# A change to a kernel

A Trainium2 kernel in raw Bass. Each change is traced through the code before it is run; then its result is given, and at the end why.

## The inputs

From the reference program:

~~~python
D_MODEL = 1024
BATCH = 1
SEQ = 256
DEPTH = 2
N_MEM = 256
HEAD_DIM = 64
MIX_WIDTH = D_MODEL
MEM_HEADS = 4
MEM_WIDTH = MEM_HEADS * HEAD_DIM
MAIN_WIDTH = MIX_WIDTH - MEM_WIDTH
SB_HEADS = MAIN_WIDTH // HEAD_DIM
CONV_WIDTH = 3
D_FF = -(-8 * D_MODEL // (3 * 256)) * 256
N_A_LAYERS = DEPTH // 2
N_B_LAYERS = DEPTH - N_A_LAYERS
BLOCK_Q = 128
EPS = 1e-6
DEPTH_2 = 1
GRID_W = 64
CTX_LEN = 256
N_MOD = 6
SGU_WIDTH = 1024
SGU_CHUNK = 128
SGU_GROUPS = 8
SGU_GROUP_DIM = SGU_WIDTH // SGU_GROUPS
GLA_HEADS = 4
GLA_KEY_DIM = D_MODEL // 2
GLA_VAL_DIM = D_MODEL
GLA_HEAD_K = GLA_KEY_DIM // GLA_HEADS
GLA_HEAD_V = GLA_VAL_DIM // GLA_HEADS
GLA_RANK = 16
GLA_GATE_NORMALIZER = 16.0
GLA_CHUNK = 64
D_FF_2 = 2816
CONV_K = 3
IN_SPLITS = (SGU_WIDTH, SGU_WIDTH, GLA_KEY_DIM, GLA_VAL_DIM, D_MODEL, D_MODEL, GLA_KEY_DIM, GLA_VAL_DIM, 2 * GLA_RANK)
D_IN = sum(IN_SPLITS)
OFF_KVG = sum(IN_SPLITS[:6])
_drawn_inputs = setup_inputs
def setup_inputs(seed=0):
    out = dict(first_inputs(seed))
    for name, value in second_inputs(seed + 1).items():
        if name != "x":
            out[name + "_2"] = value
    return out
def setup_inputs(seed=0):
    import zlib
    import numpy as np
    out = dict(_drawn_inputs(seed))
    spreads = {}
    factors = {'kv_norm': 17.176,
     'ffn_norm': 3.302,
     'mem_norm': 8.0,
     'final_norm': 2.761,
     'ctx_2': 3.027,
     'c_ctx_2': 4.365,
     'b_ada_2': 5.273,
     'sgu_ln_g_2': 26.73,
     'sgu_ln_b_2': 200.0,
     'sgu_b_2': 13.506,
     'gla_w2_2': 3.039,
     'gla_b2_2': 8.0,
     'gla_norm_g_2': 15.176,
     'ffn_conv_b_2': 64.0,
     'norm2_g_2': 5.302}
    for name, (base, spread) in spreads.items():
        noise = np.random.default_rng([zlib.crc32(name.encode()), seed]).standard_normal(out[name].shape)
        drawn = base * np.exp(spread * noise) if base else spread * noise
        out[name] = __import__('jax').numpy.asarray(drawn.astype(out[name].dtype))
    for name, factor in factors.items():
        out[name] = (out[name] * factor).astype(out[name].dtype)
    return out
~~~

## The kernel

This version passes the check below. Parts that the changes do not touch are left out, as marked.

~~~python
from contextlib import ExitStack, contextmanager
import numpy as np
import concourse.bass as bass
from concourse import mybir
P = 128
D = 1024
KC = D // P
T = 256
TT = T // P
FF = 2816
FC = FF // P
HD = 64
MAIN = 768
MC = MAIN // P
SBH = MAIN // HD
MEMH = 4
NMOD = 48
GH = 4
GCH = 64
GN = T // GCH
ROWS, COLS = 4, 64
RANK = 16
EPS = 1e-6
RING = 4
F32 = mybir.dt.float32
F32R = mybir.dt.float32r
U32 = mybir.dt.uint32
ACT = mybir.ActivationFunctionType
ALU = mybir.AluOpType
AX = mybir.AxisListType.X
EN = mybir.EngineType
ENGINES = [EN.PE, EN.Activation, EN.DVE, EN.Pool, EN.SP]
FFN_SLOTS = 3 * FC
N_SLOTS = (2 * (2 + 2) + 20 + KC + FFN_SLOTS + 12 + KC + KC + FFN_SLOTS + NMOD + 13
           + 8 + 8 + 1 + 4 + 4 + 8 + 8 + 8 + 8 + 3 * KC + FFN_SLOTS)
VEC_PARTS = [("mem_norm", 8), ("mix0", 8), ("mix1", 8), ("kv", 8), ("ffn0", 8), ("ffn1", 8), ("final", 8),
             ("norm1", 8), ("norm2", 8), ("final2", 8), ("conv", 3 * MC), ("b_ada", NMOD),
             ("gla_b2", 2 * GH), ("gla_g", 8), ("fconv", 9 * FC), ("fconv_b", FC), ("c", 16)]
VEC_AT, VEC_N = {}, 0
for _name, _n in VEC_PARTS:
    VEC_AT[_name] = VEC_N
    VEC_N += _n
class Mark:
    def __init__(self, counter, n, loop):
        self.counter, self.n, self.loop = counter, n, loop
    def value(self):
        if self.loop is None:
            return self.n
        per = self.loop.per.get(self.counter, 0)
        if self.loop.open:
            return self.n + self.loop.i * per
        return self.n + (self.loop.count - 1) * per
class Counter:
    def __init__(self, sem):
        self.sem, self.n, self.loop = sem, 0, None
    def after(self, instruction):
        instruction.then_inc(self.sem, 1)
        self.n += 1
        return Mark(self, self.n, self.loop)
    def last(self):
        return Mark(self, self.n, self.loop)
class Loop:
    def __init__(self, i, count, per):
        self.i, self.count, self.per, self.open = i, count, per, True
def wait(engine, *marks):
    for m in marks:
        if m is not None:
            engine.wait_ge(m.counter.sem, m.value())
def build(nc, stream, vec, xT, memT, ctxT, sq_consts, masks, scan_mask, sgu_bc, sgu_wT, gla_w2, out):
    pe, act, dve, pool, sp = nc.tensor, nc.scalar, nc.vector, nc.gpsimd, nc.sync
    with ExitStack() as ctx:
        def sb(name, shape, dt=F32):
            return ctx.enter_context(nc.sbuf_tensor(name, shape, dt))
        def sem(name):
            return ctx.enter_context(nc.semaphore(name))
        raw = [sb(f"raw{r}", [P, D]) for r in range(RING)]
        w_hi = [sb(f"w_hi{r}", [P, D], F32R) for r in range(RING)]
        w_lo = [sb(f"w_lo{r}", [P, D], F32R) for r in range(RING)]
        X = sb("X", [P, KC, T])
        H = (sb("H_hi", [P, KC, T], F32R), sb("H_lo", [P, KC, T], F32R))
        Y = (sb("Y_hi", [P, KC, T], F32R), sb("Y_lo", [P, KC, T], F32R))
        SQ = sb("SQ", [P, KC, T])
        RS = sb("RS", [P, 2, T])
        G = (sb("G_hi", [P, T], F32R), sb("G_lo", [P, T], F32R))
        GF = sb("GF", [P, 2, T])
        consts = sb("consts", [P, 4, P])
        mask_sb = sb("mask_sb", [P, 3, P], U32)
        scan_m = sb("scan_m", [P, GH * T])
        V = sb("V", [P, VEC_N])
        MOD = sb("MOD", [P, NMOD, 2])
        GS = sb("GS", [P, 3, KC])
        CW = sb("CW", [P, KC, P], F32R)
        ROWS4 = sb("ROWS4", [4, 512])
        EPS_COL = sb("EPS_COL", [P, 1])[:]
        CSF = sb("CSF", [P, KC, 2])
        small = sb("small", [P, 64])
        W2 = sb("W2", [P, 512])
        LR = sb("LR", [P, T])
        ARENA = sb("ARENA", [P, 24832])
        def area(at, *shape):
            n = int(np.prod(shape))
            assert at + n <= 24832
            v = ARENA[:, at:at + n]
            if len(shape) == 1:
                return v
            names = "abc"[:len(shape)]
            return v.rearrange(f"p ({' '.join(names)}) -> p {' '.join(names)}",
                               **{names[i]: shape[i] for i in range(1, len(shape))})
        PS = ctx.enter_context(nc.psum_tensor("PS", [P, 8, 512], F32))
        loaded = [sem(f"loaded{r}") for r in range(RING)]
        s_mem, s_x, s_first, s_second = sem("mem_load"), sem("x_load"), sem("first_loads"), sem("second_loads")
        s_ctx, s_late = sem("ctx_load"), sem("sgu_loads")
        s_out = sem("stored")
        hi, lo, used = Counter(sem("split_hi")), Counter(sem("split_lo")), Counter(sem("slot_used"))
        cP, cA, cD, cG = (Counter(sem(f"{e}_steps")) for e in ("pe", "act", "dve", "pool"))
        counters = [hi, lo, used, cP, cA, cD, cG]
        @contextmanager
        def loop(count, slots, act_steps, dve_steps, pool_steps=0):
            per = {hi: slots, lo: slots, used: slots, cA: act_steps, cD: dve_steps,
                   cG: pool_steps}
            assert slots % RING == 0
            start = [c.n for c in counters]
            with nc.Fori(0, count, engines=ENGINES) as i:
                this = Loop(i, count, per)
                for c in counters:
                    c.loop = this
                yield i
            this.open = False
            for c, n in zip(counters, start):
                c.loop = None
                assert c.n - n == per.get(c, 0), (c.sem, c.n - n, per.get(c, 0))
                c.n = n + count * per.get(c, 0)
        def refill():
            n = hi.n
            if n >= N_SLOTS:
                return
            r, this = n % RING, hi.loop
            step = 0 if this is None else this.i * this.per[hi]
            if n >= RING:
                sp.wait_ge(lo.sem, step + (n - RING + 1))
            sp.dma_start(raw[r][:], stream[n] if this is None else
                         stream[bass.ds(step + n, 1)].rearrange("a p n -> (a p) n")).then_inc(loaded[r], 16)
            act.wait_ge(loaded[r], (0 if this is None else this.i * (16 * this.per[hi] // RING))
                        + 16 * (n // RING + 1))
            if n >= RING:
                act.wait_ge(used.sem, step + (n - RING + 1))
            m = hi.after(act.activation(w_hi[r][:], raw[r][:], ACT.Copy))
            wait(dve, m)
            lo.after(dve.tensor_tensor(w_lo[r][:], raw[r][:], w_hi[r][:], ALU.subtract))
        def slot():
            n = used.n
            pe.wait_ge(lo.sem, n + 1 + (0 if used.loop is None else used.loop.i * used.loop.per[used]))
            return n % RING
        free = {b: [] for b in range(8)}
        def claim(*banks):
            for b in banks:
                wait(pe, *free[b])
                free[b] = []
        def emptied(banks, *marks):
            for b in banks:
                free[b] = list(marks)
        def mm3(o, wh, wl, xh, xl, start, stop):
            pe.matmul(o, wh, xh, start=start, stop=False, skip_group_check=True)
            pe.matmul(o, wh, xl, start=False, stop=False, skip_group_check=True)
            return pe.matmul(o, wl, xh, start=False, stop=stop, skip_group_check=True)
        def mm(o, w, x, start=True, stop=True):
            return pe.matmul(o, w, x, start=start, stop=stop, skip_group_check=True)
        def tall_slot(o, h, ready=()):
            r = slot()
            for k in range(KC):
                if ready:
                    wait(pe, ready[k])
                w = slice(k * P, (k + 1) * P)
                last = mm3(o, w_hi[r][:, w], w_lo[r][:, w], h[0][:, k], h[1][:, k], k == 0, k == KC - 1)
            return used.after(last)
        def wide_slot(outs, h, width, part):
            r = slot()
            per = D // width
            for kk in range(per):
                k = part * per + kk
                w = slice(kk * width, (kk + 1) * width)
                for t, o in enumerate(outs):
                    tk = slice(t * P, (t + 1) * P)
                    mm(o, h[0][:, k, tk], w_hi[r][:, w], k == 0, False)
                    mm(o, h[1][:, k, tk], w_hi[r][:, w], False, False)
                    last = mm(o, h[0][:, k, tk], w_lo[r][:, w], False, k == KC - 1)
            return used.after(last)
        def gain(name, c):
            at = VEC_AT[name] + c
            return V[:, at:at + 1]
        def fence(*engines):
            for e in engines:
                wait(e, cA.last(), cD.last(), cG.last())
        def run(tasks):
            while tasks:
                try:
                    next(tasks[0])
                    return
                except StopIteration:
                    tasks.pop(0)
        def finish(tasks):
            while tasks:
                run(tasks)
        def project(count, h, evac, bg=None, ready=(), bg_steps=1, then=None):
            def one(i, straight):
                b = used.n % RING
                if straight:
                    claim(b)
                m = tall_slot(PS[:, b, 0:T], h, ready if straight and i == 0 else ())
                marks = evac(i, PS[:, b, 0:T], m)
                if straight:
                    emptied([b], *marks)
                if then and i == count - 1:
                    then(i)
                refill()
                if then and i != count - 1:
                    then(i)
            k0 = 0
            if count >= 2 * RING and bg is None and not ready and then is None:
                claim(0, 1, 2, 3)
                k0 = count // RING * RING
                with loop(count // RING, RING, *[RING * s for s in evac.steps]) as i:
                    for k in range(RING):
                        one(i * RING + k, False)
                emptied(range(4), cA.last(), cD.last())
            for k in range(k0, count):
                one(k, True)
                for _ in range(bg_steps):
                    run(bg)
        def project_tokens(width, h, dst, banks, bg=None, bg_steps=1):
            claim(*banks)
            for part in range(KC * width // D):
                m = wide_slot([PS[:, b, 0:width] for b in banks], h, width, part)
                if part == KC * width // D - 1:
                    wait(act, m)
                    m = cA.after(act.activation(dst, PS[:, banks[0]:banks[1] + 1, 0:width], ACT.Copy))
                    emptied(banks, m)
                refill()
                for _ in range(bg_steps):
                    run(bg)
            return m
        def at_chunk(buf, i):
            if type(i) is int:
                return buf[:, i]
            return buf[:, bass.ds(i, 1)].rearrange("p a t -> p (a t)")
        def copy_out(buf, before=None):
            def evac(i, o, m):
                wait(act, m, before)
                return [cA.after(act.activation(at_chunk(buf, i), o, ACT.Copy))]
            evac.steps = (1, 0)
            return evac
        def split(src, dst, ready, shift=None, low=None):
            wait(act, ready)
            if shift is None:
                a = cA.after(act.activation(dst[0], src, ACT.Copy))
                if low is not None:
                    wait(pool, a, ready)
                    return cG.after(pool.tensor_tensor(dst[1], src, dst[0], ALU.subtract))
                wait(dve, a, ready)
                return cD.after(dve.tensor_tensor(dst[1], src, dst[0], ALU.subtract))
            a = cA.after(act.activation(dst[0], src, ACT.Identity, bias=shift))
            wait(dve, a, ready)
            return cD.after(dve.scalar_tensor_tensor(dst[1], src, shift, dst[0], ALU.add, ALU.subtract))
        def power(dst, src, scale, m):
            wait(act, m)
            m = cA.after(act.activation(dst, src, ACT.Ln, bias=EPS_COL, scale=scale))
            wait(act, m)
            return cA.after(act.activation(dst, dst, ACT.Exp, scale=-0.5))
        def squares(src, ready, at=SQ):
            marks = []
            for c in range(0, KC, 2):
                wait(act, *(ready[c:c + 2] if type(ready) is list else [ready]))
                m = cA.after(act.activation(at[:, c:c + 2], src[:, c:c + 2], ACT.Square))
                marks += [m, m]
            return marks
        def sum_squares(marks, b=4, at=SQ):
            claim(b)
            for k in range(KC):
                wait(pe, marks[k])
                last = mm(PS[:, b, 0:T], ONES, at[:, k], k == 0, k == KC - 1)
            return cP.after(last)
        def inverse_rms(m, dst, b=4):
            m = power(dst, PS[:, b, 0:T], 1.0 / D, m)
            emptied([b], m)
            return m
        def apply_norm(src, g, rs, m_rs, dst, shift=None, via=SQ):
            wait(dve, m_rs)
            marks, outs = [], []
            for c in range(KC + 1):
                if c < KC:
                    marks.append(cD.after(dve.scalar_tensor_tensor(via[:, c], src[:, c], g(c), rs,
                                                                   ALU.mult, ALU.mult)))
                if c:
                    k = c - 1
                    outs.append(split(via[:, k], (dst[0][:, k], dst[1][:, k]), marks[k], shift and shift(k),
                                      low="pool" if shift is None and k % 2 else None))
                yield
            return outs
        def whole(task, refills=0):
            left = KC + 1 - refills
            while True:
                left -= 1
                if refills and -refills <= left < 0:
                    refill()
                try:
                    next(task)
                except StopIteration as e:
                    return e.value
        def silu_set():
            act.preload_act_table(ACT.Silu)
        def exp_set():
            act.preload_act_table_set("natural_log_exp_and_others")
        MEM = area(0, KC, T)
        n_second = 0
        sp.dma_start(V[:], vec).then_inc(s_first, 16)
        sp.dma_start(MEM, memT).then_inc(s_mem, 16)
        sp.dma_start(consts[:], sq_consts).then_inc(s_first, 16)
        for dst, src in ((mask_sb[:], masks), (scan_m[:], scan_mask), (W2[0:RANK, :], gla_w2[0]),
                         (W2[32:32 + RANK, :], gla_w2[1])):
            pool.dma_start(dst, src).then_inc(s_second, 16)
            n_second += 16
        IDENT, ONES, TRI, SEL = consts[:, 0], consts[:, 1], consts[:, 2], consts[0:4, 3, 0:2]
        m0 = cD.after(dve.memset(CW[:].bitcast(U32), 0))
        m1 = cD.after(dve.memset(EPS_COL, EPS))
        silu_set()
        for e in (pe, act, dve, pool):
            e.wait_ge(s_first, 2 * 16)
        cv = V[:, VEC_AT["c"]:VEC_AT["c"] + 16].rearrange("p (k b) -> p k b", b=2)
        m = cA.after(act.activation(CSF[:], cv, ACT.Silu))
        wait(act, m0, m1)
        m_cw = split(CSF[:], (CW[:, :, 0:2], CW[:, :, 2:4]), m)
        exp_set()
        act.wait_ge(s_mem, 16)
        sq = squares(MEM, None)
        for _ in range(RING):
            refill()
        sp.dma_start(X[:], xT).then_inc(s_x, 16)
        def modulation(g, rows=2, cols=3, held=False, bg=None):
            claim(rows)
            wait(pe, m_cw)
            for part in range(4):
                r = slot()
                for kk in range(2):
                    k = part * 2 + kk
                    w = slice(kk * 512, (kk + 1) * 512)
                    mm(PS[:, rows, :], CW[:, k], w_hi[r][:, w], k == 0, False)
                    last = mm(PS[:, rows, :], CW[:, k], w_lo[r][:, w], False, k == KC - 1)
                m = used.after(last)
                if not held:
                    refill()
                if part < 3:
                    run(bg)
            def turn():
                wait(act, m, *mod_read[-1:])
                a = cA.after(act.activation(ROWS4[0:4, :], PS[0:4, rows, :], ACT.Copy))
                emptied([rows], a)
                yield
                claim(cols)
                wait(pe, a)
                for i in range(4):
                    last = mm(PS[:, cols, 2 * i:2 * i + 2], ROWS4[0:4, i * P:(i + 1) * P], SEL, i == 0, True)
                t = cP.after(last)
                mod_read.append(t)
                wait(dve, t)
                at = VEC_AT["b_ada"] + 4 * g
                d = cD.after(dve.tensor_tensor(
                    MOD[:, 4 * g:4 * g + 4], PS[:, cols, 0:8].rearrange("p (c b) -> p c b", b=2),
                    V[:, at:at + 4].unsqueeze(2).to_broadcast([P, 4, 2]), ALU.add))
                emptied([cols], d)
                yield
            return turn()
        mod_read = []
        KM = [area(19712 + 512 * l, 2, T) for l in range(2)]
        VM = [area(20736 + 512 * l, TT, 256) for l in range(2)]
# ... lines 375 to 383 left out
        def first_norm():
            nonlocal h_ready
            wait(act, cD.last(), cG.last())
            act.wait_ge(s_x, 16)
            dve.wait_ge(s_x, 16)
            sq = squares(X, None)
            yield
            s = sum_squares(sq, 5)
            yield
            m_rs = inverse_rms(s, RS[:, 1], 5)
            yield
            h_ready = yield from apply_norm(X, lambda c: gain("mix0", c), RS[:, 1], m_rs, H)
        h_ready = None
        bg = [first_norm()]
        for l in range(2):
            project(2, Y, copy_out(KM[l]), bg, mem_ready if l == 0 else (), bg_steps=2)
            if l == 0:
                whole(turn)
            m_vm = project_tokens(256, Y, VM[l], (6, 7), bg, bg_steps=2)
        finish(bg)
        def memory_attention(q, l, EX, PT, ready, bs, os, dst):
            wait(pe, ready)
            claim(*bs)
# ... lines 407 to 463 left out
        y_ready = [None] * KC
        def down(ready, first=False, final=False):
            r = slot()
            wait(pe, ready)
            for c in range(KC):
                w = slice(c * P, (c + 1) * P)
                last = mm3(PS[:, 4 + c // 2, (c % 2) * T:(c % 2 + 1) * T], w_hi[r][:, w], w_lo[r][:, w],
                           G[0][:], G[1][:], first and c % 2 == 0, final)
            return used.after(last)
        def hidden(d, after_down=None):
            wait(act, after_down)
            split(GF[:, 1], (G[0][:], G[1][:]), d)
        JB = 4
        def ffn(pair, ready, steps, last_loops=0, bg=None, tail=None):
# ... lines 478 to 502 left out
        def swiglu_pair(j, parity, before, ready):
            gb, ub = 2 * parity, 2 * parity + 1
            m = tall_slot(PS[:, gb, 0:T], H, ready)
            wait(act, m, before)
            a = cA.after(act.activation(GF[:, 0], PS[:, gb, 0:T], ACT.Silu))
            refill()
            m = tall_slot(PS[:, ub, 0:T], H)
            wait(dve, m, a, before)
            d = cD.after(dve.tensor_tensor(GF[:, 1], PS[:, ub, 0:T], GF[:, 0], ALU.mult))
            refill()
            return d
# ... lines 514 to 530 left out
            def __init__(self, scale=None):
                self.scale = scale
            def __call__(self, i, o, m):
                wait(dve, m)
                if self.scale is None:
                    d = cD.after(dve.tensor_tensor(X[:, i], o, X[:, i], ALU.add))
                else:
                    d = cD.after(dve.scalar_tensor_tensor(X[:, i], o, self.scale(i), X[:, i],
                                                          ALU.mult, ALU.add))
                self.added = d
                return [d]
            def square(self, i):
                wait(act, self.added)
                a = cA.after(act.activation(SQ[:, i], X[:, i], ACT.Square))
                wait(pool, a)
                if i:
                    wait(pool, self.sum)
                    a = cG.after(pool.tensor_tensor(SQ[:, 0], SQ[:, 0], SQ[:, i], ALU.add))
                self.sum = a
        def output_projection(y, ready, scale=None, bg=()):
            fence(act)
            res = Residual(scale)
            bg = list(bg)
            project(KC, y, res, bg, ready, then=res.square, bg_steps=1)
            finish(bg)
            claim(4)
            wait(pe, res.sum)
            return cP.after(mm(PS[:, 4, 0:T], ONES, SQ[:, 0]))
        QP = area(0, 2, T)
        CG = area(1024, MC, T)
        CU = area(5120, MC, T + 2)
        CV = area(6784, MC, T)
        m_pad = cD.after(dve.memset(CU[:, :, 0:2], 0.0))
        conv_ready = [None] * MC
        def tap3(t, c):
            at = VEC_AT["conv"] + t * MC + c
            return V[:, at:at + 1]
        def conv_input(i, o, m):
            wait(dve, m, c_ready[i])
            d = cD.after(dve.tensor_tensor(CU[:, i, 2:T + 2], o, CG[:, i], ALU.mult))
            cu_ready.append(d)
            return [d]
        def conv_taps(i):
            d = cu_ready[i]
            wait(act, d, m_pad)
            a = cA.after(act.activation(CV[:, i], CU[:, i, 0:T], ACT.Copy, scale=tap3(0, i)))
            wait(dve, a, d)
            for t in (1, 2):
                d = cD.after(dve.scalar_tensor_tensor(CV[:, i], CU[:, i, t:t + T], tap3(t, i), CV[:, i],
                                                      ALU.mult, ALU.add))
                if t == 1:
                    wait(dve, d)
            conv_ready[i] = d
        c_ready, cu_ready, gated = [], [], []
        def keep_c(i, o, m):
            wait(act, m)
            c_ready.append(cA.after(act.activation(CG[:, i], o, ACT.Copy)))
            return [c_ready[-1]]
        def gate_b(i, o, m):
            wait(dve, m, conv_ready[i])
            gated.append(cD.after(dve.tensor_tensor(CV[:, i], o, CV[:, i], ALU.mult)))
            return [gated[i]]
        def gated_split(i):
            y_ready[i] = split(CV[:, i], (Y[0][:, i], Y[1][:, i]), gated[i])
        fence(act)
        project(2, H, copy_out(QP), None, h_ready)
        bg = [memory_attention(QP, 0, area(8448, 8, T), area(10496, 4, 512), cA.last(),
                               (4, 5, 6, 7), (4, 5), Y)]
        project(MC, H, keep_c, bg)
        project(MC, H, conv_input, bg, then=conv_taps)
        project(MC, H, gate_b, bg, then=gated_split)
# ... lines 602 to 605 left out
        ready = whole(apply_norm(X, lambda c: gain("ffn0", c), RS[:, 0], m_rs, H), 4)
# ... lines 607 to 610 left out
        KS = area(21760, MC, T)
        VS = area(23296, TT, MAIN)
        QB1 = area(0, KC, T)
        NB = 3 * P
        HG = 2
        NG = SBH // HG
        IN_FLIGHT = 3
        ZS = area(2048, IN_FLIGHT * HG, NB)
        LN = area(4352, IN_FLIGHT * HG, NB)
        AM = area(6656, SBH, NB)
        FMASK = area(11264, P)
# ... lines 622 to 635 left out
        def kv_norm():
            nonlocal kv_ready
            fence(dve)
            kv_ready = yield from apply_norm(X, lambda c: gain("kv", c), RS[:, 0], m_rs, Y)
        fence(act)
        CTX, CSQ = area(15488, KC, T), area(17536, KC, T)
        fence(sp)
        sp.dma_start(CTX, ctxT).then_inc(s_ctx, 16)
        kv_ready = None
        bg = [kv_norm()]
# ... lines 646 to 649 left out
        project(MC, H, copy_out(QB1), bg, bg_steps=2)
        m_q = cA.last()
        def in_flight(g):
            g = g % IN_FLIGHT
            return slice(g * HG, (g + 1) * HG)
# ... lines 655 to 751 left out
        def keep_k(i, o, m):
            wait(act, m)
            k_marks.append(cA.after(act.activation(KS[:, i], o, ACT.Copy)))
            return [k_marks[-1]]
        wait(dve, m_am, m_fm)
        dve.wait_ge(s_second, n_second)
        bg.append(stick_breaking())
        project(MC, Y, keep_k, bg, kv_ready, bg_steps=2)
# ... lines 760 to 763 left out
        bg = [stick_output()]
        finish(bg)
        SH1, SC1, G1, SH2, SC2, G2 = (lambda c, b=0, k=k: MOD[:, 8 * k + c, b:b + 1] for k in range(6))
        def scaled_gain(i, k, b, name):
            at = VEC_AT[name]
            return cD.after(dve.scalar_tensor_tensor(GS[:, i], MOD[:, 8 * k:8 * k + 8, b], 1.0,
                                                     V[:, at:at + 8], ALU.add, ALU.mult))
        def context_rms():
            nonlocal m_ctx
# ... lines 773 to 781 left out
            for k in range(KC):
                wait(pe, sq[k])
                last = mm(PS[:, 5, 0:T], ONES, CSQ[:, k], k == 0, k == KC - 1)
                if k % 4 == 3:
                    s = cP.after(last)
                    yield
            m_ctx = inverse_rms(s, RS[:, 1], 5)
        def context_norm():
            nonlocal ctx_ready
            m_rs = m_ctx
            ctx_ready = yield from apply_norm(CTX, lambda c: GS[:, 0, c:c + 1], RS[:, 1], m_rs, Y,
                                              lambda c: SH1(c, 1), CSQ)
        m_ctx = ctx_ready = None
        fence(act)
        BC = area(20736, 3, D)
        WS = area(23808, KC, P)
        for dst, src in ((BC, sgu_bc), (WS, sgu_wT)):
            act.dma_start(dst, src).then_inc(s_late, 16)
        s = output_projection(H, y_ready, bg=[context_rms()])
        m_rs = inverse_rms(s, RS[:, 0])
        turn = modulation(5, rows=6, cols=7, held=True)
        ready = whole(apply_norm(X, lambda c: gain("ffn1", c), RS[:, 0], m_rs, H), 4)
        next(turn)
        silu_set()
        m_down = ffn(swiglu_pair, ready, (2, 2, 0), last_loops=1, bg=[turn], tail=[context_norm()])
        exp_set()
        UB, VSB = area(0, KC, T), area(2048, TT, D)
        RB, GA = area(4096, KC, T), area(6144, KC, T)
        GB = area(8192, KC, T)
        KB, QB, VB = area(10240, GH, T), area(11264, GH, T), area(12288, TT, D)
        QD = area(14336, 2, GH, T)
        KI, KD = area(0, 2, GH, T), area(2048, 2, GH, T)
        CKI, CKD = area(6144, 2, GH, T), area(8192, 2, GH, T)
        ST = [area(at, 2 * GH, 256) for at in (16384, 18432, 0, 10240)]
        SC = KD
        LA = SQ[:].rearrange("p (d h) t -> p d h t", d=2)
        KDT = SQ[:].rearrange("p c (a t) -> p (c a) t", a=2)
        def flat(ap):
            return ap.rearrange("p h t -> p (h t)")
        def lr_out(i, o, m):
            wait(act, m)
            return [cA.after(act.activation(LR[:], o, ACT.Copy))]
        def values(h, bg, steps=1):
            project_tokens(512, h, VB[:, :, 0:512], (0, 1), bg, steps)
            return project_tokens(512, h, VB[:, :, 512:1024], (2, 3), bg, steps)
        def block1_end():
            nonlocal h_ready
            x_ready = add_down(m_down)
            wait(act, *x_ready)
            sq = squares(X, x_ready)
            yield
            s = sum_squares(sq)
            yield
            m_rs = inverse_rms(s, RS[:, 0])
            wait(dve, m_rs)
            marks = []
            for c in range(KC):
# ... lines 839 to 849 left out
        bg = [block1_end()]
        run(bg)
        project(1, Y, lr_out, bg, bg_steps=2)
        m_lr = cA.last()
        project(GH, Y, copy_out(KB), bg, bg_steps=2)
        m_kb = cA.last()
        m_vb = values(Y, bg, 2)
        finish(bg)
        def log_decays(tmp, m_lr):
            for d in range(2):
                claim(4 + 2 * d, 5 + 2 * d)
                wait(pe, m_lr)
                for hh in range(GH):
                    last = mm(PS[:, 4 + 2 * d + hh // 2, (hh % 2) * T:(hh % 2 + 1) * T],
                              W2[32 * d:32 * d + RANK, hh * P:(hh + 1) * P],
                              LR[32 * d:32 * d + RANK, :], hh % 2 == 0, True)
                m = cP.after(last)
                wait(dve, m, cD.last())
                for hh in range(GH):
                    m = cD.after(dve.tensor_scalar(LA[:, d, hh], PS[:, 4 + 2 * d + hh // 2,
                                                                    (hh % 2) * T:(hh % 2 + 1) * T],
                                                   gain("gla_b2", d * GH + hh), None, ALU.add))
                emptied((4 + 2 * d, 5 + 2 * d), m)
                yield
            ms = []
            for d in range(2):
                wait(dve, m)
                n = cD.after(dve.scalar_tensor_tensor(tmp[:, d], LA[:, d], -1.0, LA[:, d], ALU.mult, ALU.min))
                wait(act, n)
                n = cA.after(act.activation(tmp[:, d], tmp[:, d], ACT.Exp))
                wait(act, n)
                ms.append(cA.after(act.activation(tmp[:, d], tmp[:, d], ACT.Ln, bias=1.0)))
                yield
            for d in range(2):
                wait(dve, ms[d])
                m = cD.after(dve.scalar_tensor_tensor(tmp[:, d], LA[:, d], 0.0, tmp[:, d], ALU.min,
                                                      ALU.subtract))
                yield
            return m
# ... lines 889 to 945 left out
        bg = [context_states()]
# ... lines 947 to 951 left out
        def spatial_gating():
# ... lines 953 to 975 left out
            for t in range(TT):
                m = cD.after(dve.tensor_scalar(VSB[:, t], VSB[:, t], mv[:, t, 0:1], rstd[:, t:t + 1],
                                               ALU.subtract, ALU.mult))
                wait(dve, m)
                m = cD.after(dve.tensor_tensor(VSB[:, t], VSB[:, t], BC[:, 0], ALU.mult))
                yield
                wait(dve, m)
                m = cD.after(dve.tensor_tensor(VSB[:, t], VSB[:, t], BC[:, 1], ALU.add))
                yield
            wait(pe, m)
            pe.wait_ge(s_late, 2 * 16)
            for c in range(KC):
# ... lines 988 to 990 left out
                for t in range(TT):
                    last = mm(PS[:, b, (c % 2) * T + t * P:(c % 2) * T + (t + 1) * P],
                              VSB[:, t, c * P:(c + 1) * P], WS[:, c], c % 2 == 0 and t == 0, True)
                if c % 2 == 0:
                    continue
                m = cP.after(last)
                yield
                wait(dve, m, mu)
# ... lines 999 to 1001 left out
                for k in range(2):
                    m = cD.after(dve.tensor_tensor(
                        v4[:, k], PS[:, b, k * T:(k + 1) * T].rearrange("p (t q) -> p t q", t=TT),
                        bs[:, k].unsqueeze(1).to_broadcast([P, TT, P]), ALU.add))
                emptied([b], m)
                wait(dve, m)
# ... lines 1008 to 1010 left out
                yield
        bg = [spatial_gating()]
        project(1, H, lr_out, bg)
        m_lr = cA.last()
        project(GH, H, copy_out(KB), bg)
        m_kb = cA.last()
        project(GH, H, copy_out(QB), bg)
        m_qb = cA.last()
        m_vb = values(H, bg)
        finish(bg)
        DEC = small[:, 32:64].rearrange("p (d h n) -> p d h n", d=2, h=GH)
        def linear_attention():
            fence(act)
            fence(dve)
            pool.wait_ge(s_second, n_second)
            m = yield from log_decays(KI, m_lr)
            for d in range(2):
                wait(dve, m)
                src, dst = flat(KI[:, d]), flat(LA[:, d])
                if d:
                    src, dst = src[:, ::-1], dst[:, ::-1]
                m_la = cD.after(dve.tensor_tensor_scan(dst, scan_m[:], src, 0.0, ALU.mult, ALU.add))
                yield
            kds = []
            for d in range(2):
                e = 0 if d else GCH - 1
                b4 = LA[:, d].rearrange("p h (n t) -> p (h n) t", n=GN)
                k4 = KD[:, d].rearrange("p h (n t) -> p (h n) t", n=GN)
                wait(dve, m_la)
                m = cD.after(dve.tensor_tensor(k4, b4[:, :, e:e + 1].to_broadcast([P, GH * GN, GCH]), b4,
                                               ALU.subtract))
                wait(act, m)
                cA.after(act.activation(DEC[:, d].rearrange("p h n -> p (h n)"), b4[:, :, e], ACT.Exp,
                                        scale=1.0 / 16))
                kds.append(cA.after(act.activation(KD[:, d], KD[:, d], ACT.Exp, scale=1.0 / 16)))
                yield
            exps = []
            for d in range(2):
                cA.after(act.activation(QD[:, d], LA[:, d], ACT.Exp, scale=1.0 / 16))
                exps.append(cA.after(act.activation(KI[:, d], LA[:, d], ACT.Exp, scale=-1.0 / 16)))
                wait(dve, kds[d], m_kb)
                m_kd = cD.after(dve.tensor_tensor(KD[:, d], KD[:, d], KB, ALU.mult))
                yield
            for d in range(2):
                wait(dve, exps[d], m_qb)
                cD.after(dve.scalar_tensor_tensor(QD[:, d], QB, float(P) ** -0.5, QD[:, d], ALU.mult, ALU.mult))
                m_qk = cD.after(dve.tensor_tensor(KI[:, d], KI[:, d], KB, ALU.mult))
                yield
            wait(act, exps[1])
# ... lines 1060 to 1063 left out
            SCF = SC.rearrange("p d h (t c) -> p d (h t) c", t=TT)
            for d in range(2):
                bs = (4 + 2 * d, 5 + 2 * d)
                claim(*bs)
                for i in range(8):
                    tk = slice(i % 2 * P, (i % 2 + 1) * P)
                    last = mm(PS[:, bs[i // 4], (i % 4) * P:(i % 4 + 1) * P], KI[:, d, i // 2, tk],
                              QD[:, d, i // 2, tk])
                m = cP.after(last)
                wait(dve, m, m0)
                m_sc = cD.after(dve.copy_predicated(
# ... lines 1075 to 1078 left out
            wait(dve, m_sc)
            m_sc = cD.after(dve.tensor_tensor(SC[:, 0], SC[:, 0], SC[:, 1], ALU.add))
            wait(pe, m_t)
            wait(dve, cA.last())
            for n in range(GN - 1):
                m_st = None
                for i in range(2 * GH):
                    hh, d = i % GH, i // GH
                    b = 4 + i // 2
                    if i % 2 == 0:
                        claim(b)
                    cn = n if d == 0 else GN - 1 - n
                    t, o = cn // 2, GCH * (cn % 2)
                    last = mm(PS[:, b, (i % 2) * 256:(i % 2 + 1) * 256], KDT[o:o + GCH, i * TT + t],
                              VB[o:o + GCH, t, hh * 256:(hh + 1) * 256], i % 2 == 0, True)
                    if i % 2 == 0:
                        continue
                    m = cP.after(last)
                    wait(dve, m, states[n])
                    for k in (i - 1, i):
                        hh = k % GH
                        m_st = cD.after(dve.scalar_tensor_tensor(
                            ST[n + 1][:, k], ST[n][:, k], DEC[:, d, hh, cn:cn + 1],
                            PS[:, b, (k % 2) * 256:(k % 2 + 1) * 256], ALU.mult, ALU.add))
                    emptied([b], m_st)
                    if i % 4 == 3:
# ... lines 1105 to 1160 left out
        def ob_split(hh):
            two = slice(2 * hh, 2 * hh + 2)
            m = split(SQ[:, two], (H[0][:, two], H[1][:, two]), obs[hh])
            ob_ready.extend([m, m])
        states, obs, ob_ready, silu_r, head_bank = [None], [], [], [], 3
        def branch_a(i, o, m):
            wait(dve, m, sg)
            return [cD.after(dve.tensor_tensor(GA[:, i], o, GA[:, i], ALU.mult))]
        bg = [linear_attention()]
# ... lines 1170 to 1199 left out
        def branch_b(i, o, m):
            wait(dve, m, sgb)
            d = cD.after(dve.tensor_tensor(GB[:, i], o, GB[:, i], ALU.mult))
            wait(dve, d, m_a)
            e = cD.after(dve.tensor_tensor(GB[:, i], GA[:, i], GB[:, i], ALU.add))
            merged.append(e)
            return [d]
        def merged_split(i):
            y_ready[i] = split(GB[:, i], (Y[0][:, i], Y[1][:, i]), merged[i])
# ... lines 1209 to 1215 left out
        ready = whole(apply_norm(X, lambda c: GS[:, 2, c:c + 1], RS[:, 0], m_rs, H, lambda c: SH2(c)), 4)
        next(turn)
        IMG = area(0, ROWS + 2, COLS + 2)
        ACC = area(512, 2, ROWS, COLS)
# ... lines 1220 to 1222 left out
        def column(name, j):
            at = VEC_AT[name]
            return V[:, at + j:at + j + 1] if type(j) is int else V[:, bass.ds(j + at, 1)]
        def tap(t, j):
            return column("fconv", j + t * FC)
# ... lines 1228 to 1261 left out
        OUT = area(0, KC, T)
        for c in range(KC):
            m = cD.after(dve.scalar_tensor_tensor(OUT[:, c], X[:, c], gain("final2", c), RS[:, 0],
                                                  ALU.mult, ALU.mult))
            if c % 4 == 3:
                wait(sp, m)
                sp.dma_start(out[:, c - 3:c + 1], OUT[:, c - 3:c + 1]).then_inc(s_out, 16)
        sp.wait_ge(s_out, 2 * 16)
def _tall(w, first, count):
    return w[:, first * P:(first + count) * P].reshape(KC, P, count, P).transpose(2, 1, 0, 3).reshape(count, P, D)
def _wide(w, first, width):
    per = D // width
    return w[:, first:first + width].reshape(KC // per, per, P, width).transpose(0, 2, 1, 3) \
        .reshape(KC // per, P, D)
def _ffn(gate, up, down):
    g, u, d = _tall(gate, 0, FC), _tall(up, 0, FC), down.reshape(FC, P, D)
    parts = [g[0:1], u[0:1]]
    for j in range(1, FC):
        parts += [g[j:j + 1], u[j:j + 1], d[j - 1:j]]
    return parts + [d[FC - 1:]]
def _fm(a):
    return np.ascontiguousarray(a.T.reshape(-1, P, a.shape[0]).transpose(1, 0, 2))
def _cols(v):
    v = v.reshape(-1, v.shape[-1])
    return v.reshape(v.shape[0], -1, P).transpose(2, 0, 1).reshape(P, -1)
def layout(i):
    w_ada = i["w_ada_2"][0]
    ada = [_wide(w_ada, g * 512, 512) for g in range(NMOD // 4)]
    a_in, w_in, kv, b_in = i["a_in"][0], i["w_in_2"][0], i["w_kv_shared"], i["b_in"][0]
    at = np.cumsum([0, 8, 8, 4, 8, 8, 8, 4, 8])
    u, vs, q, r, ga, gb, k, v, lr_at = (int(a) for a in at)
    wlr = np.zeros((D, P), np.float32)
    wlr[:, 0:RANK] = w_in[:, lr_at * P:lr_at * P + RANK]
    wlr[:, 32:32 + RANK] = w_in[:, lr_at * P + RANK:lr_at * P + 2 * RANK]
# ... lines 1296 to 1310 left out
    parts += [_tall(w_in, r, 24), *ada[6:10], _tall(i["w_br_a_2"][0], 0, KC), ada[10]]
    parts += [_tall(i[n][0], 0, KC) for n in ("w_br_b_2", "w_o_2")]
    parts += [ada[11]]
    parts += _ffn(up[:, :FF], up[:, FF:], i["ffn_w_down_2"][0])
    stream = np.concatenate(parts)
    assert stream.shape == (N_SLOTS, P, D), stream.shape
    c2 = np.stack([i["c_2"][0], i["c_ctx_2"]])
    vec = {
        "mem_norm": _cols(i["mem_norm"]), "mix0": _cols(i["mix_norm"][0]), "mix1": _cols(i["mix_norm"][1]),
        "kv": _cols(i["kv_norm"]), "ffn0": _cols(i["ffn_norm"][0]), "ffn1": _cols(i["ffn_norm"][1]),
        "final": _cols(i["final_norm"]), "norm1": _cols(i["norm1_g_2"]), "norm2": _cols(i["norm2_g_2"]),
        "final2": _cols(i["final_norm_g_2"]), "conv": _cols(i["conv_w"][0]), "b_ada": _cols(i["b_ada_2"]),
        "gla_b2": _cols(i["gla_b2_2"][0]), "gla_g": _cols(i["gla_norm_g_2"]),
        "fconv": _cols(i["ffn_conv_w_2"][0].reshape(9, FF)), "fconv_b": _cols(i["ffn_conv_b_2"]),
        "c": c2.reshape(2, KC, P).transpose(2, 1, 0).reshape(P, 16),
    }
    vec = np.ascontiguousarray(np.concatenate([vec[n] for n, _ in VEC_PARTS], axis=1))
    a, b = np.arange(P)[:, None], np.arange(P)[None, :]
    consts = np.stack([a == b, a + b >= 0, a >= b, a % 2 == b], axis=1).astype(np.float32)
    same = a // GCH == b // GCH
    masks = np.stack([a < b, same & (a <= b), same & (a >= b)], axis=1).astype(np.uint32)
    scan = np.broadcast_to((np.arange(GH * T) % GCH != 0).astype(np.float32), (P, GH * T)).copy()
    bc = np.stack([i["sgu_ln_g_2"][0], i["sgu_ln_b_2"][0], i["sgu_b_2"][0].reshape(D)])
    w2 = i["gla_w2_2"][0]
    return {
        "stream": stream, "vec": vec, "xT": _fm(i["x"][0]), "memT": _fm(i["mem"][0]), "ctxT": _fm(i["ctx_2"][0]),
        "sq_consts": consts, "masks": masks, "scan_mask": scan,
        "sgu_bc": np.ascontiguousarray(np.broadcast_to(bc, (P, 3, D))),
        "sgu_wT": np.ascontiguousarray(i["sgu_w_2"][0].transpose(2, 0, 1)),
        "gla_w2": np.ascontiguousarray(w2),
    }
def kernel(**inputs):
    import concourse.bacc as bacc
    from concourse.bass_utils import run_bass_kernel_spmd
    arrays = layout({k: np.asarray(v) for k, v in inputs.items()})
    nc = bacc.Bacc("TRN2", target_bir_lowering=False, num_devices=1, dynamic_dma_scratch_size=1024)
    args = [nc.dram_tensor(k, a.shape, mybir.dt.from_np(a.dtype), kind="ExternalInput").ap()
            for k, a in arrays.items()]
    out = nc.dram_tensor("outT", (P, KC, T), F32, kind="ExternalOutput").ap()
    build(nc, *args, out)
    r = run_bass_kernel_spmd(nc, [arrays], core_ids=[0])
    got = r.results[0]["outT"]
    return np.ascontiguousarray(got.transpose(2, 1, 0).reshape(1, T, D))
~~~

## The check

Each version is built for the chip and then run in the instruction-level simulator with its race detector on. The run must end, and the outputs must be finite and agree with the reference within bounds. A version can fail by a data race, a semaphore race, a deadlock, NaN or inf, wrong values, a read of memory that it has not written, or a refusal by the build. The simulator fills memory that was never written with NaN and refuses most reads of bytes that still belong to an earlier tile. The race detector takes semaphore waits and drains, with what follows from them, as order. Queue order serves between TensorE's matmuls and transposes, except in the row-tile case below; on another engine it does not order a compute instruction's write after an earlier compute instruction's read, whatever the distance. It also counts as data races, when nothing orders them, two engines on one PSUM bank and 32-partition quadrant, reads included; two matmuls from different row tiles of one tiling mode into one bank and quadrant; and two Pool instructions in which different Q7 cores both read or both write the same 16 partitions, the cores being counted from each operand's start partition. A wait on an engine's compute instruction covers its earlier compute instructions. Most reads of SBUF or PSUM bytes last written under another tensor's name are refused, padding included.

## Change 1, to the kernel above

~~~diff
--- before.py
+++ after.py
@@ -22,6 +22,7 @@
 RANK = 16
 EPS = 1e-6
 RING = 4
+RAW = 6
 F32 = mybir.dt.float32
 F32R = mybir.dt.float32r
 U32 = mybir.dt.uint32
@@ -73,7 +74,7 @@
             return ctx.enter_context(nc.sbuf_tensor(name, shape, dt))
         def sem(name):
             return ctx.enter_context(nc.semaphore(name))
-        raw = [sb(f"raw{r}", [P, D]) for r in range(RING)]
+        raw = [sb(f"raw{r}", [P, D]) for r in range(RAW)]
         w_hi = [sb(f"w_hi{r}", [P, D], F32R) for r in range(RING)]
         w_lo = [sb(f"w_lo{r}", [P, D], F32R) for r in range(RING)]
         X = sb("X", [P, KC, T])
@@ -107,18 +108,19 @@
             return v.rearrange(f"p ({' '.join(names)}) -> p {' '.join(names)}",
                                **{names[i]: shape[i] for i in range(1, len(shape))})
         PS = ctx.enter_context(nc.psum_tensor("PS", [P, 8, 512], F32))
-        loaded = [sem(f"loaded{r}") for r in range(RING)]
+        loaded = [sem(f"loaded{r}") for r in range(RAW)]
         s_mem, s_x, s_first, s_second = sem("mem_load"), sem("x_load"), sem("first_loads"), sem("second_loads")
         s_ctx, s_late = sem("ctx_load"), sem("sgu_loads")
         s_out = sem("stored")
         hi, lo, used = Counter(sem("split_hi")), Counter(sem("split_lo")), Counter(sem("slot_used"))
         cP, cA, cD, cG = (Counter(sem(f"{e}_steps")) for e in ("pe", "act", "dve", "pool"))
-        counters = [hi, lo, used, cP, cA, cD, cG]
+        fetched = Counter(None)
+        counters = [fetched, hi, lo, used, cP, cA, cD, cG]
         @contextmanager
         def loop(count, slots, act_steps, dve_steps, pool_steps=0):
-            per = {hi: slots, lo: slots, used: slots, cA: act_steps, cD: dve_steps,
+            per = {fetched: slots, hi: slots, lo: slots, used: slots, cA: act_steps, cD: dve_steps,
                    cG: pool_steps}
-            assert slots % RING == 0
+            assert slots % RING == 0 and slots % RAW == 0
             start = [c.n for c in counters]
             with nc.Fori(0, count, engines=ENGINES) as i:
                 this = Loop(i, count, per)
@@ -130,23 +132,31 @@
                 c.loop = None
                 assert c.n - n == per.get(c, 0), (c.sem, c.n - n, per.get(c, 0))
                 c.n = n + count * per.get(c, 0)
+        def load():
+            n = fetched.n
+            fetched.n += 1
+            if n >= N_SLOTS:
+                return
+            this = lo.loop
+            step = 0 if this is None else this.i * this.per[lo]
+            if n >= RAW:
+                sp.wait_ge(lo.sem, step + (n - RAW + 1))
+            sp.dma_start(raw[n % RAW][:], stream[n] if this is None else
+                         stream[bass.ds(step + n, 1)].rearrange("a p n -> (a p) n")).then_inc(loaded[n % RAW], 16)
         def refill():
+            load()
             n = hi.n
             if n >= N_SLOTS:
                 return
-            r, this = n % RING, hi.loop
+            r, q, this = n % RING, n % RAW, hi.loop
             step = 0 if this is None else this.i * this.per[hi]
-            if n >= RING:
-                sp.wait_ge(lo.sem, step + (n - RING + 1))
-            sp.dma_start(raw[r][:], stream[n] if this is None else
-                         stream[bass.ds(step + n, 1)].rearrange("a p n -> (a p) n")).then_inc(loaded[r], 16)
-            act.wait_ge(loaded[r], (0 if this is None else this.i * (16 * this.per[hi] // RING))
-                        + 16 * (n // RING + 1))
+            act.wait_ge(loaded[q], (0 if this is None else this.i * (16 * this.per[hi] // RAW))
+                        + 16 * (n // RAW + 1))
             if n >= RING:
                 act.wait_ge(used.sem, step + (n - RING + 1))
-            m = hi.after(act.activation(w_hi[r][:], raw[r][:], ACT.Copy))
-            wait(dve, m)
-            lo.after(dve.tensor_tensor(w_lo[r][:], raw[r][:], w_hi[r][:], ALU.subtract))
+            m = hi.after(act.activation(w_hi[r][:], raw[q][:], ACT.Copy))
+            wait(dve, m)
+            lo.after(dve.tensor_tensor(w_lo[r][:], raw[q][:], w_hi[r][:], ALU.subtract))
         def slot():
             n = used.n
             pe.wait_ge(lo.sem, n + 1 + (0 if used.loop is None else used.loop.i * used.loop.per[used]))
@@ -216,7 +226,7 @@
                 if then and i != count - 1:
                     then(i)
             k0 = 0
-            if count >= 2 * RING and bg is None and not ready and then is None:
+            if False:
                 claim(0, 1, 2, 3)
                 k0 = count // RING * RING
                 with loop(count // RING, RING, *[RING * s for s in evac.steps]) as i:
@@ -332,6 +342,8 @@
         exp_set()
         act.wait_ge(s_mem, 16)
         sq = squares(MEM, None)
+        for _ in range(RAW - RING):
+            load()
         for _ in range(RING):
             refill()
         sp.dma_start(X[:], xT).then_inc(s_x, 16)
~~~

### Trace

1. The hunks, in order.
   - `RAW = 6` is a new constant beside `RING = 4`.
   - `raw` grows from 4 to 6 SBUF tensors of `[P, D]` fp32.
   - `loaded` grows from 4 to 6 semaphores. `fetched = Counter(None)` is a Python-side counter without a semaphore and joins `counters`.
   - `loop` gains `fetched: slots` in `per` and an assertion `slots % RAW == 0`.
   - `load()` takes over the DMA and the SP wait. `refill()` calls it, reads `raw[q]` with `q = n % 6`, and writes `w_hi[r]`, `w_lo[r]` with `r = n % 4`.
   - `project` turns its looped path off with `if False:`.
   - The prologue adds `RAW - RING` = 2 calls of `load()` before the four refills.

2. First loads, by hand. Two `load()` calls issue slots 0 and 1 into raw0 and raw1, leaving `fetched.n` = 2. The refills for hi n = 0..3 then load slots 2..5 into raw2..raw5. None has `n >= RAW`, so SP does not wait. The activation for n = 0 waits `loaded[0]` ≥ 16*(0//6+1) = 16, which slot 0's DMA gives. `Copy` reads raw0 only after its full increment, so the first reads find written bytes.

3. A middle trip in straight code: hi n = 10. `load()` has `fetched.n` = 12, buffer 0, and SP waits `lo` ≥ 12-6+1 = 7. The previous tenant of raw0 is slot 6, whose split is the 7th `lo` increment. That DVE subtract itself waited for the activation that reads raw0, through `wait(dve, m)`. Both readers of raw0 are finished before the overwrite. The activation for n = 10 reads raw4, waiting `loaded[4]` ≥ 16*(10//6+1) = 32. Slots 4 and 10 are the two DMAs on that semaphore.

4. Can two DMAs share one `loaded` semaphore in flight? Slot n+6 on it waits `lo` ≥ n+1, and that `lo` follows the activation that waited for slot n's full 16. They are therefore ordered, and no mixed count can satisfy the wait.

5. Can SP block on a split that comes later on its own path? The load of slot n+2, issued in the refill for n, needs `lo` ≥ n-3, hence the split of slot n-4. Its refill was issued four refills earlier, and its data was loaded earlier still. No cycle arises from these lines.

6. Weights: the activation still waits `used` ≥ n-4+1 before rewriting `w_hi[r]`. `w_lo[r]` is written after `wait(dve, m)` on that activation, which carries the wait. This protection is unchanged by the different raw index.

7. Loops. `this.per[lo]` equals slots, and the wait value for loaded advances 16*slots//6 per trip. With 12 slots (`JB` = 4 at three per j) that is 32, two DMAs per buffer per trip, and 12 is a multiple of both 4 and 6. The looping lines of `ffn` are left out, so the actual slot count is not settled here. `fetched` has no semaphore, but no `wait` takes a mark from it; `cP` entries use `per.get`. The loop's end check compares `fetched.n` with slots, and `load()` increments before returning, so the count agrees.

8. Stream end: in straight code `if n >= N_SLOTS: return` stops loads. Inside a loop n is the first trip's index, so the last trip could reach two slots further than before. Whether it passes `N_SLOTS` depends on left-out lines of `ffn`.

9. `if False:` sends every `project` down the straight path, with `claim(b)` and `emptied([b], *marks)` per chunk. The removed block took its waits with it: one claim of banks 0..3 and a final `emptied`. The straight path replaces both per bank. `evac` with an integer `i` uses `buf[:, i]` in `at_chunk`, which is legal.

10. Space. Does the added 8 KiB per partition fit? All tensors are entered on one `ExitStack`, so all live together. Bytes per partition:
   - `raw` 6*4096 = 24576; `w_hi` 16384; `w_lo` 16384: 57344.
   - `X` 8192, `H` 16384, `Y` 16384, `SQ` 8192: 106496.
   - `RS` 2048, `G` 2048, `GF` 2048, `consts` 2048: 114688.
   - `mask_sb` 1536, `scan_m` 4096: 120320.
   - `V`: ten parts of 8 = 80, conv 18, b_ada 48, gla_b2 8, gla_g 8, fconv 198, fconv_b 22, c 16, so 398 columns, 1592 bytes: 121912.
   - `MOD` 384, `GS` 96, `CW` 4096: 126488.
   - `ROWS4` 2048 (four partitions, but reserved on all), `EPS_COL` 4, `CSF` 64, `small` 256: 128860.
   - `W2` 2048, `LR` 1024: 131932.
   - `ARENA` 24832*4 = 99328: 231260.

11. Against the limit: the Trainium skill's SBUF page gives 224 KiB active per partition on trn2, which is 229376 bytes, less a DMA scratch. The sum is 1884 bytes above even the whole active size, before any scratch or padding.

12. Does the sum contradict the passing version? Without the two new buffers it is 223068 bytes. That is above the page's roughly 208 KiB usable figure, which assumes a 16 KiB scratch. The kernel asks for `dynamic_dma_scratch_size=1024`, so a smaller scratch explains the fit: 223068 + 1024 = 224092, below 229376 with 5284 bytes left. The change needs 8192. Unprinted tensors could only enlarge the total.

13. Could a tensor be released early or aliased? `sb` uses `ctx.enter_context` and nothing closes it before `build` ends. The scratch views come from `area`, which slices `ARENA` and frees nothing. The shortfall stands.

14. Weighing: the ring indices, load waits and reuse waits trace clean. The stream end inside a loop remains undecided. The overflow is certain on every schedule and comes first, at allocation, most likely on `ARENA`, the last and largest tensor. The forecast is a refusal by the build for lack of SBUF space.

Verdict before the run: the build refuses it (chance of passing: 3 in 100).

### Result

The version was refused by the build.

~~~text
AssertionError: ran out of SBUF while allocating tensor ARENA (dt.float32[128, 24832]); need 99328B, have 96224B (base=133120, top=229344)
  line 1362, in kernel: build(nc, *args, out)
  line 100, in build: ARENA = sb("ARENA", [P, 24832])
  line 74, in sb: return ctx.enter_context(nc.sbuf_tensor(name, shape, dt))
~~~

## Trying a fix

Steps 10 to 13 found this fault. ARENA needs 99328B and has 96224B, so 3104B must go. Of each 128-column CW block, only four columns give rows that are read; overlapping windows shrink 4096B to 624B. Step 8's possible two-slot overrun gets stream padding.

~~~diff
--- before.py
+++ after.py
@@ -91,5 +91,5 @@
         MOD = sb("MOD", [P, NMOD, 2])
         GS = sb("GS", [P, 3, KC])
-        CW = sb("CW", [P, KC, P], F32R)
+        CW = sb("CW", [P, 4 * KC + P - 4], F32R)
         ROWS4 = sb("ROWS4", [4, 512])
         EPS_COL = sb("EPS_COL", [P, 1])[:]
@@ -339,5 +339,6 @@
         m = cA.after(act.activation(CSF[:], cv, ACT.Silu))
         wait(act, m0, m1)
-        m_cw = split(CSF[:], (CW[:, :, 0:2], CW[:, :, 2:4]), m)
+        CW4 = CW[:, 0:4 * KC].rearrange("p (k b) -> p k b", b=4)
+        m_cw = split(CSF[:], (CW4[:, :, 0:2], CW4[:, :, 2:4]), m)
         exp_set()
         act.wait_ge(s_mem, 16)
@@ -356,6 +357,6 @@
                     k = part * 2 + kk
                     w = slice(kk * 512, (kk + 1) * 512)
-                    mm(PS[:, rows, :], CW[:, k], w_hi[r][:, w], k == 0, False)
-                    last = mm(PS[:, rows, :], CW[:, k], w_lo[r][:, w], False, k == KC - 1)
+                    mm(PS[:, rows, :], CW[:, 4 * k:4 * k + P], w_hi[r][:, w], k == 0, False)
+                    last = mm(PS[:, rows, :], CW[:, 4 * k:4 * k + P], w_lo[r][:, w], False, k == KC - 1)
                 m = used.after(last)
                 if not held:
@@ -1327,4 +1328,5 @@
     stream = np.concatenate(parts)
     assert stream.shape == (N_SLOTS, P, D), stream.shape
+    stream = np.concatenate([stream, np.zeros((RAW - RING, P, D), np.float32)])
     c2 = np.stack([i["c_2"][0], i["c_ctx_2"]])
     vec = {
~~~

CW falls to 624B, or 640B if padded, freeing at least 3456B against the 3104B missing. Each window keeps its own four columns first; later columns only fill PSUM rows that printed lines never read, and the memset covers all 156 columns. The padding gives a last looped trip two harmless slots. Left-out lines that use CW or allocate SBUF, and the simulator's first run of the six-buffer ring, are the remaining risks. Chance of passing: 80 in 100.

The patched version passed the check.

The pass confirms that the smaller `CW` frees enough space and that the outputs still agree; it was not run on a chip. For the check the patch cures the fault and keeps the six buffers. It gives up the zeros in PSUM rows that no printed line reads. The stream padding guesses at left-out `ffn` lines; no run tested it alone. `scan_m`, whose 64-column pattern repeats 16 times, might be another place to shrink.

## Why change 1 failed

The rule that decides is that all tensors live at once must fit below the allocator's top; the message shows it, and the sizes come from the code. Before the change nothing but spare room protected these lines: by the message's own base and top, 5088 bytes would remain after `ARENA` without the two new buffers. They take 8192 bytes, and nothing is freed before `ARENA` is allocated.

On a chip. The build refuses this version, so no program exists and nothing reaches a chip.

The trace in hindsight. Steps 10 and 11 decided it: as sums of tensor sizes, 131932 bytes before `ARENA` and 231260 with it are right. The real base is 1188 above the first sum, and the real top is 32 below 229376.

One number is off. Step 12 says "with 5284 bytes left"; the allocator's figures give 5088 for the kernel without the extra buffers. The conclusion that 8192 does not fit holds.

Step 7 left the slot count of the loops open. The patched version keeps the loop assertion and the load counts, so its pass shows that the slot count of every loop built is a multiple of 4 and of 6; the count itself stays unprinted. Step 8 stays open: the patched version adds two slots to the stream, and its pass does not tell whether the look-ahead ever reaches them.

To carry over. When a change adds SBUF, for instance by deepening a buffer ring, add up in bytes per partition every tensor live at once, later allocations, scratch and padding included, and compare the sum with the space there is.
